# A change to a kernel

A Trainium2 kernel in Tile. Each change is traced through the code before it is run; then its result is given, and at the end why.

## The inputs

From the reference program:

~~~python
D_MODEL = 1024
BATCH = 1
SEQ = 256
DEPTH = 2
N_A_LAYERS = DEPTH // 2
N_B_LAYERS = DEPTH - N_A_LAYERS
D_FF = ((8 * D_MODEL // 3 + 255) // 256) * 256
N_FFN_PER_LAYER = 2
POOL_WINDOWS = (2, 4, 8, 16)
POOL_GROUPS = len(POOL_WINDOWS)
POOL_GROUP_DIM = D_MODEL // POOL_GROUPS
ATTN_GROUPS = ((128, 1), (512, 4), (2048, 16))
N_ATTN_GROUPS = len(ATTN_GROUPS)
HEAD_DIM = 64
HEADS_PER_GROUP = D_MODEL // (2 * HEAD_DIM)
QKV_WIDTH = N_ATTN_GROUPS * HEADS_PER_GROUP * HEAD_DIM
O_WIDTH = HEADS_PER_GROUP * HEAD_DIM
ROPE_THETA = 10000.0
N_NORMS_PER_LAYER = 6
RMS_EPS = 1e-6
NEG_BIG = -1e30
kernel_name = "yoco_pool_dilated_attn_macaron"
_drawn_inputs = setup_inputs
def setup_inputs(seed: int = 0) -> dict:
    key = jax.random.key(seed)
    ks = jax.random.split(key, 16)
    f32 = jnp.float32
    def w(k, shape, fan_in):
        return jax.random.normal(k, shape, f32) * (fan_in ** -0.5)
    x = jax.random.normal(ks[0], (BATCH, SEQ, D_MODEL), f32)
    offset = jax.random.randint(ks[1], (BATCH, 1), 0, 1024, dtype=jnp.int32)
    positions = (jnp.arange(SEQ, dtype=jnp.int32)[None, :] + offset).astype(jnp.int32)
    norm_gain = 1.0 + 0.05 * jax.random.normal(ks[2], (DEPTH, N_NORMS_PER_LAYER, D_MODEL), f32)
    ffn_w_gate = w(ks[3], (DEPTH, N_FFN_PER_LAYER, D_MODEL, D_FF), D_MODEL)
    ffn_w_up = w(ks[4], (DEPTH, N_FFN_PER_LAYER, D_MODEL, D_FF), D_MODEL)
    ffn_w_down = w(ks[5], (DEPTH, N_FFN_PER_LAYER, D_FF, D_MODEL), D_FF)
    pool_w_in = w(ks[6], (N_A_LAYERS, D_MODEL, D_MODEL), D_MODEL)
    pool_w_group = w(ks[7], (N_A_LAYERS, POOL_GROUPS, POOL_GROUP_DIM, POOL_GROUP_DIM), POOL_GROUP_DIM)
    pool_scale = 1.0 + 0.1 * jax.random.normal(ks[8], (N_A_LAYERS, D_MODEL), f32)
    pool_w_out = w(ks[9], (N_A_LAYERS, D_MODEL, D_MODEL), D_MODEL)
    kv_norm_gain = 1.0 + 0.05 * jax.random.normal(ks[10], (D_MODEL,), f32)
    w_k = w(ks[11], (D_MODEL, QKV_WIDTH), D_MODEL)
    w_v = w(ks[12], (D_MODEL, QKV_WIDTH), D_MODEL)
    attn_w_q = w(ks[13], (N_B_LAYERS, D_MODEL, QKV_WIDTH), D_MODEL)
    attn_w_o = w(ks[14], (N_B_LAYERS, O_WIDTH, D_MODEL), O_WIDTH)
    return {
        "x": x, "positions": positions, "norm_gain": norm_gain,
        "ffn_w_gate": ffn_w_gate, "ffn_w_up": ffn_w_up, "ffn_w_down": ffn_w_down,
        "pool_w_in": pool_w_in, "pool_w_group": pool_w_group, "pool_scale": pool_scale,
        "pool_w_out": pool_w_out, "kv_norm_gain": kv_norm_gain, "w_k": w_k, "w_v": w_v,
        "attn_w_q": attn_w_q, "attn_w_o": attn_w_o,
    }
def setup_inputs(seed=0):
    import zlib
    import numpy as np
    out = dict(_drawn_inputs(seed))
    spreads = {}
    factors = {}
    for name, (base, spread) in spreads.items():
        noise = np.random.default_rng([zlib.crc32(name.encode()), seed]).standard_normal(out[name].shape)
        drawn = base * np.exp(spread * noise) if base else spread * noise
        out[name] = __import__('jax').numpy.asarray(drawn.astype(out[name].dtype))
    for name, factor in factors.items():
        out[name] = (out[name] * factor).astype(out[name].dtype)
    return out
~~~

## The kernel

This version passes the check below. Parts that the changes do not touch are left out, as marked.

~~~python
import math
from contextlib import ExitStack, nullcontext
import numpy as np
import concourse.bass as bass
import concourse.tile as tile
from concourse import mybir
from concourse._compat import with_exitstack
from concourse.masks import make_identity
F32 = mybir.dt.float32
F32R = mybir.dt.float32r
BF16 = mybir.dt.bfloat16
I32 = mybir.dt.int32
AF = mybir.ActivationFunctionType
ALU = mybir.AluOpType
PSUM = bass.MemoryType.PSUM
P = 128
S = 256
D = 1024
FF = 2816
NF = FF // P
KC = D // P
POOL_WINDOWS = (2, 4, 8, 16)
NG = 5
TAIL = 6
DMA_SUMS = (2, 3)
WARM = 64
EPS = 1e-6
MAGIC = 12582912.0
SIN_MAX = 3.1415925
def two_pi_parts():
    parts, rest = [], 2.0 * math.pi
    for _ in range(4):
        e = math.floor(math.log2(abs(rest)))
        q = 2.0 ** (e - 7)
        c = math.floor(rest / q) * q
        parts.append(c)
        rest -= c
    return parts
@with_exitstack
def trunk_kernel(ctx: ExitStack, tc: tile.TileContext, x, pos, gains, pscale, ws, wq, invf, amask, pmat, icnt, out):
    nc = tc.nc
    cp = ctx.enter_context(tc.tile_pool(name="cp", bufs=1))
    rawp = ctx.enter_context(tc.tile_pool(name="rawp", bufs=3))
    xyp = ctx.enter_context(tc.tile_pool(name="xyp", bufs=2))
    hlp = ctx.enter_context(tc.tile_pool(name="hlp", bufs=6))
    atp = ctx.enter_context(tc.tile_pool(name="atp", bufs=2))
    s8p = ctx.enter_context(tc.tile_pool(name="s8p", bufs=5))
    s4p = ctx.enter_context(tc.tile_pool(name="s4p", bufs=1))
    gp = ctx.enter_context(tc.tile_pool(name="gp", bufs=1))
    sc4 = ctx.enter_context(tc.tile_pool(name="sc4", bufs=2))
    sc2 = ctx.enter_context(tc.tile_pool(name="sc2", bufs=7))
    sc1 = ctx.enter_context(tc.tile_pool(name="sc1", bufs=1))
    st = ctx.enter_context(tc.tile_pool(name="st", bufs=4))
    accp = ctx.enter_context(tc.tile_pool(name="accp", bufs=4, space=PSUM))
    gup = ctx.enter_context(tc.tile_pool(name="gup", bufs=2, space=PSUM))
    tpp = ctx.enter_context(tc.tile_pool(name="tpp", bufs=2, space=PSUM))
    h = [cp.tile([P, D], F32, name=f"h{i}") for i in range(2)]
    for k in range(2):
        nc.sync.dma_start(h[0][:, k * 512 : (k + 1) * 512], x[0:P, k * 512 : (k + 1) * 512])
    first_units = []
    ident = cp.tile([P, P], F32, name="ident")
    make_identity(nc, ident)
    nhalf = cp.tile([P, 1], F32, name="nhalf")
    nc.gpsimd.memset(nhalf, -0.5)
    zeros = cp.tile([P, P], BF16, name="zeros")
    nc.vector.memset(zeros, 0.0)
    warm = gup.tile([P, 512], F32, tag="gu", name="warm")
    for _ in range(WARM):
        nc.tensor.matmul(warm[:, 0:P], zeros, zeros, start=True, stop=True)
    block_no = [0]
    last = {}
    def load_raw(pool=rawp, tag="raw", raw=None, at=None):
        b = block_no[0]
        raw = pool.tile([P, 2, 1024], F32, tag=tag, name=f"{tag}{b}") if raw is None else raw
        for k in range(2) if at is None else (at,):
            last["dma"] = nc.sync.dma_start(raw[:, k], ws[b, :, k * 1024 : (k + 1) * 1024])
        block_no[0] += at != 0
        return raw
    def parts(raw, k, n=1024, xy=False):
        pool, tag = (xyp, "xy") if xy else (hlp, "hl")
        hl = pool.tile([P, 2, 1024], F32R, tag=tag, name="hl")
        nc.scalar.copy(hl[:, 0, :n], raw[:, k, :n])
        last["dve"] = nc.vector.tensor_sub(hl[:, 1, :n], raw[:, k, :n], hl[:, 0, :n])
        return hl[:, 0], hl[:, 1]
    def form(raw):
        hi, lo = [hlp.tile([P, 2, 1024], F32R, tag="hl", name=f"hl_{z}") for z in ("hi", "lo")]
        nc.scalar.copy(hi, raw)
        last["dve"] = nc.vector.tensor_sub(lo, raw, hi)
        return [(hi[:, k], lo[:, k]) for k in range(2)]
    def load_units(n, xy=False):
        units = []
        for b in range(n // 2):
            raw = load_raw()
            units += [parts(raw, k, xy=xy and b == 0) for k in range(2)]
        return units
    def load_form():
        return form(load_raw())
    def load_q_raw(pr, b):
        raw = rawp.tile([P, 2, 1024], F32, tag="raw", name=f"rawq{pr}{b}")
        nc.sync.dma_start(raw[:, :, :768], wq[pr * 2 + b])
        return raw
    def mm(o, l, r, start, stop):
        nc.tensor.matmul(o, l, r, start=start, stop=stop)
    def proj_mm(o, aT, i, units, n, nk=8, only=None):
        per = nk // len(units)
        for q, u in enumerate(units):
            if only is not None and q != only:
                continue
            for k in range(per):
                kc = q * per + k
                lo, hi = k * n, (k + 1) * n
                t = slice(i * P, (i + 1) * P)
                mm(o, aT[:, 0, kc, t], u[0][:, lo:hi], kc == 0, False)
                mm(o, aT[:, 0, kc, t], u[1][:, lo:hi], False, False)
                mm(o, aT[:, 1, kc, t], u[0][:, lo:hi], False, kc == nk - 1)
    def row_mm(f, l_hi, l_lo, u, first, last):
        mm(f[0], l_hi, u[0][:, 0:512], first, False)
        mm(f[1], l_hi, u[0][:, 512:1024], first, False)
        mm(f[0], l_hi, u[1][:, 0:512], False, False)
        mm(f[1], l_hi, u[1][:, 512:1024], False, False)
        mm(f[0], l_lo, u[0][:, 0:512], False, last)
        mm(f[1], l_lo, u[0][:, 512:1024], False, last)
    def half_mm(f, k, l_hi, l_lo, u, first, last):
        n = slice(k * 512, (k + 1) * 512)
        mm(f[k], l_hi, u[0][:, n], first, False)
        mm(f[k], l_hi, u[1][:, n], False, False)
        mm(f[k], l_lo, u[0][:, n], False, last)
    def in_turn(key):
        return tc.issue_after(last[key].ins) if key in last else nullcontext()
    def load_gain(idx, tag):
        g = gp.tile([P, D], F32, tag=tag, name=f"gain_{tag}_{idx}")
        for k in range(2):
            c = slice(k * 512, (k + 1) * 512)
            with in_turn("dma"):
                nc.sync.dma_start(g[:, c], gains[idx : idx + 1, c].to_broadcast([P, 512]))
        return g
    def rstd_of(halves, name):
        ss = st.tile([P, 2], F32, tag="ss", name=f"ss_{name}")
        for k in range(2):
            jk = sc1.tile([P, 512], BF16, tag="junk", bufs=1, name=f"jk_{name}{k}")
            nc.scalar.activation(jk, halves[k], AF.Square, scale=1.0 / 32.0, accum_out=ss[:, k : k + 1])
        ms = st.tile([P, 1], F32, tag="ms", name=f"ms_{name}")
        nc.vector.scalar_tensor_tensor(ms, ss[:, 0:1], EPS, ss[:, 1:2], op0=ALU.add, op1=ALU.add)
        rs = st.tile([P, 1], F32, tag="rs", name=f"rs_{name}")
        nc.gpsimd.tensor_tensor(rs, ms, nhalf, op=ALU.pow)
        return rs
    def post(i, f, gain, half, name, done=None):
        rs = rstd_of(f, f"p{name}{i}")
        y = sc4.tile([P, D], F32, tag="y", name=f"y_{name}{i}")
        for k in range(2):
            c = slice(k * 512, (k + 1) * 512)
            if half:
                nc.vector.scalar_tensor_tensor(y[:, c], f[k], 0.5, gain[:, c], op0=ALU.mult, op1=ALU.mult)
            else:
                nc.vector.tensor_mul(y[:, c], f[k], gain[:, c])
        for k in range(2):
            c = slice(k * 512, (k + 1) * 512)
            nc.vector.scalar_tensor_tensor(h[i][:, c], y[:, c], rs, h[i][:, c], op0=ALU.mult, op1=ALU.add)
            if done is not None:
                done(i, c)
    def transposed(i, src, dst, name, sums=None):
        for b in range(2):
            tp = tpp.tile([P, 4, P], F32, tag="tp", name=f"tp_{name}{i}{b}")
            for c in range(4):
                k = b * 4 + c
                nc.tensor.transpose(tp[:, c], src[:, k * P : (k + 1) * P], ident)
            d = dst[:, :, b * 4 : b * 4 + 4, i * P : (i + 1) * P]
            nc.scalar.copy(d[:, 0], tp)
            nc.vector.tensor_sub(d[:, 1], tp, d[:, 0])
            if sums is not None:
                sums.tp[i, b] = tp
    class Sums:
        def __init__(self, name):
            self.name = name
            self.out = atp.tile([P, 4, 2, 4, P], F32R, tag="aT", name=f"S_{name}")
            self.a, self.tp = {}, {}
        def tmp(self, k):
            return sc2.tile([P, 4, P], F32, tag="w2", name=f"sum_{self.name}{k}")
        def add(self, i):
            for b in range(2):
                self.add_half(i, b, self.tp.pop((i, b)))
        def add_half(self, i, b, tp):
            a = self.a
            if (i, b) != (1, 1):
# ... lines 185 to 190 left out
            if (i, b) == (1, 1):
                nc.vector.tensor_sub(a[1, 0], tp, a[1, 0])
                self.parts(0, a[1, 0])
                nc.vector.scalar_tensor_tensor(a[0, 0], a[0, 0], -1.0, a[1, 0], op0=ALU.mult, op1=ALU.subtract)
                self.parts(1, a[0, 0])
                nc.vector.scalar_tensor_tensor(a[0, 1], a[0, 1], -1.0, a[0, 0], op0=ALU.mult, op1=ALU.subtract)
                self.parts(3, a[0, 1])
        def parts(self, k, src):
            nc.scalar.copy(self.out[:, k, 0], src)
            nc.vector.tensor_sub(self.out[:, k, 1], src, self.out[:, k, 0])
    def row_rstd(i, name):
        return rstd_of([h[i][:, 0:512], h[i][:, 512:1024]], f"q{name}{i}")
    def norm(i, gain, name, rs=None, split=True):
        rs = row_rstd(i, name) if rs is None else rs
        y = sc4.tile([P, D], F32, tag="y", name=f"n_{name}{i}")
        for k in range(2):
            c = slice(k * 512, (k + 1) * 512)
            nc.vector.tensor_mul(y[:, c], h[i][:, c], gain[:, c])
        nc.vector.tensor_scalar_mul(y[:, 0:512], y[:, 0:512], rs)
        if split:
            nc.scalar.mul(y[:, 512:1024], y[:, 512:1024], rs)
        else:
            nc.vector.tensor_scalar_mul(y[:, 512:1024], y[:, 512:1024], rs)
        return y
    def pre(i, gain, aT, name):
        transposed(i, norm(i, gain, name), aT, name)
    def new_aT(name):
        return atp.tile([P, 2, KC, S], F32R, tag="aT", name=f"aT_{name}")
    def acc_pair(name):
        return [accp.tile([P, 512], F32, tag="acc", name=f"acc_{name}{k}") for k in range(2)]
    def ffn(n, aT, sums, boundary, middle=None, late=None):
        h2 = [s8p.tile([P, 2, 4, S], F32R, tag="s8", name=f"h2_{n}_{c}") for c in range(NG)]
        h2.append(s4p.tile([P, 2, 2, S], F32R, tag="s4", name=f"h2_{n}_{NG}"))
        act, prod = {}, {}
        def temp(name):
            return sc2.tile([P, 512], F32, tag="w2", name=f"{name}_{n}")
        def gate(c, i, g):
            w = g.shape[-1]
            act[c, i] = temp(f"s{c}{i}")
            nc.scalar.activation(act[c, i][:, :w], g, AF.Silu)
        def up(c, i, u):
            w = u.shape[-1]
            prod[c, i] = temp(f"m{c}{i}")
            nc.vector.tensor_mul(prod[c, i][:, :w], u, act[c, i][:, :w])
        def turn(c, i, nt=4):
            tp = tpp.tile([P, 4, P], F32, tag="tp", name=f"htp_{n}_{c}{i}")
            for k in range(nt):
                nc.tensor.transpose(tp[:, k], prod[c, i][:, k * P : (k + 1) * P], ident)
            d = h2[c][:, :, :nt, i * P : (i + 1) * P]
            nc.scalar.copy(d[:, 0], tp[:, :nt])
            nc.vector.tensor_sub(d[:, 1], tp[:, :nt], d[:, 0])
        def both(ps, units, qs=range(4)):
            for q in qs:
                for i in range(2):
                    proj_mm(ps[i], aT, i, units, 512, only=q)
        def bank():
            return accp.tile([P, 512], F32, tag="acc", name=f"st{n}")
        def product(ps, a, units, start):
            for k in range(4):
                u = [z[:, (k % 2) * 512 : (k % 2) * 512 + 512] for z in units[k // 2]]
# ... lines 251 to 259 left out
        def plain(i, j):
            return lambda z, k: aT[:, z, j * 4 + k, i * P : (i + 1) * P]
        def summed(s):
            return lambda z, k: sums.out[:, s, z, k]
        def add(dst, src, k):
            if k in DMA_SUMS:
                nc.gpsimd.dma_start(dst, src, accum_op=ALU.add)
            else:
                nc.vector.tensor_add(dst, dst, src)
        def pair(c, turns):
            g = [gup.tile([P, 512], F32, tag="gu", name=f"g_{n}_{c}{i}") for i in range(2)]
            us = load_form()
            both(g, us + us, (0,))
            turns[0]()
            both(g, us + us, (1,))
            x, y = [load_raw(xyp, "xy") for _ in range(2)]
            px = bank()
            product(px, plain(0, 0), form(x), True)
            p1 = temp("p1")
            nc.scalar.copy(p1, px)
            turns[1]()
            z = load_raw()
            add(x, y, 0)
            py = bank()
            product(py, summed(0), form(x), True)
            p5 = temp("p5")
            nc.scalar.copy(p5, py)
            us = load_form()
            both(g, us + us, (2, 3))
            for i in range(2):
                gate(c + 1, i, g[i])
            add(x, z, 1)
            product(px, summed(1), form(x), False)
            u1 = temp("u1")
            nc.scalar.copy(u1, px)
            product(py, summed(3), form(z), False)
            c01 = temp("c01")
            nc.vector.scalar_tensor_tensor(c01, py, -1.0, u1, op0=ALU.mult, op1=ALU.subtract)
            add(y, z, 2)
            g = [gup.tile([P, 512], F32, tag="gu", name=f"u_{n}_{c}{i}") for i in range(2)]
            us = load_form()
            both(g, us + us, (0, 1))
            product(px, summed(2), form(y), False)
            c11 = temp("c11")
            nc.vector.scalar_tensor_tensor(c11, px, -1.0, p5, op0=ALU.mult, op1=ALU.subtract)
            w = load_raw()
            pz = bank()
            product(pz, plain(0, 1), form(w), True)
            nc.vector.tensor_add(p1, pz, p1)
            gate(c, 0, p1)
            up(c, 0, c01)
            add(x, w, 3)
            product(px, plain(1, 1), form(x), False)
            gate(c, 1, px)
            up(c, 1, c11)
            us = load_form()
            both(g, us + us, (2,))
            turn(c, 0)
            both(g, us + us, (3,))
            for i in range(2):
                up(c + 1, i, g[i])
        units = first_units + (load_units(4) if first_units else load_units(8, True))
        first_units[:] = []
        gu = [acc_pair(f"b{n}{i}") for i in range(2)]
        if n == 0:
            for z in range(2):
                both([gu[0][z], gu[1][z]], units[z * 4 : z * 4 + 4])
        for i in range(2):
            if n > 0:
                proj_mm(gu[i][0], aT, i, units[:4], 512)
                proj_mm(gu[i][1], aT, i, units[4:], 512)
            gate(0, i, gu[i][0])
            up(0, i, gu[i][1])
        pair(1, [lambda: turn(0, 0), lambda: turn(0, 1)])
        if middle is not None:
            middle()
        def turns12():
            turn(1, 1)
            turn(2, 0)
        pair(3, [turns12, lambda: turn(2, 1)])
        units = load_units(4)
        ps = [gup.tile([P, 512], F32, tag="gu", name=f"g_{n}_{NG}{i}") for i in range(2)]
# ... lines 342 to 355 left out
        def down(c, i, u):
            d = h2[c // 4][:, :, c % 4, i * P : (i + 1) * P]
            row_mm(f[i], d[:, 0], d[:, 1], u, c == 0, c == NF - 1)
# ... lines 359 to 366 left out
        for i in range(2):
            if i == 0 or n == 3:
                for k in range(2):
                    for t in range(TAIL):
                        c = NF - TAIL + t
                        d = h2[c // 4][:, :, c % 4, i * P : (i + 1) * P]
                        half_mm(f[i], k, d[:, 0], d[:, 1], tail[t], c == 0, c == NF - 1)
            else:
                for t in range(TAIL):
                    down(NF - TAIL + t, i, tail[t])
            boundary(i, f[i])
    class Bound:
        def __init__(self, n, post_idx, half, pre_idx, sums=False):
            self.n, self.half, self.idx = n, half, (post_idx, pre_idx)
            self.want, self.sums = sums, None
        def prepare(self):
            self.gpost = load_gain(self.idx[0], "post")
            self.gpre = load_gain(self.idx[1], "pre")
            self.aT = new_aT(self.n)
            self.sums = Sums(self.n) if self.want else None
        def first(self, i, f):
            post(i, f, self.gpost, self.half, self.n)
        def second(self, i):
            self.y = norm(i, self.gpre, self.n)
        def third(self, i):
            transposed(i, self.y, self.aT, self.n, self.sums)
            if self.sums is not None:
                self.sums.add(i)
        def __call__(self, i, f):
            self.first(i, f)
            self.second(i)
            self.third(i)
    gpre = load_gain(0, "pre")
    aT = new_aT("x")
    sums = Sums("x")
    with tc.manual_schedule(engines={mybir.EngineType.DVE, mybir.EngineType.Activation}):
        y = norm(0, gpre, "x")
        raws = [load_raw(at=0)]
        first_units += [parts(raws[0], 0, xy=True)]
        nc.sync.dma_start(h[1], x[P:, :])
        transposed(0, y, aT, "x", sums)
        rs = row_rstd(1, "x")
        load_raw(at=1, raw=raws[0])
        first_units += [parts(raws[0], 1, xy=True)]
        y = norm(1, gpre, "x", rs, False)
        raws.append(load_raw())
        first_units += [parts(raws[1], 0)]
        transposed(1, y, aT, "x", sums)
        first_units += [parts(raws[1], 1)]
    for i in range(2):
        sums.add(i)
    pi32 = cp.tile([P, 2], I32, name="pi32")
    ivf = cp.tile([P, 32], F32, name="ivf")
    posf = cp.tile([P, 2], F32, name="posf")
    ang = cp.tile([P, 2, 32], F32, name="ang")
    nt = cp.tile([P, 2, 32], F32, name="nt")
    ctab = cp.tile([P, 2, 2, 32], F32, name="ctab")
    stab = cp.tile([P, 2, 2, 32], F32, name="stab")
    wr = cp.tile([P, 2, 32], F32, name="wr")
    def rope_tables():
        with in_turn("dma"), in_turn("dve"):
# ... lines 428 to 441 left out
            nc.vector.tensor_scalar(ang, ang, SIN_MAX, -SIN_MAX, op0=ALU.min, op1=ALU.max)
            nc.scalar.activation(ctab[:, :, 0], nt, AF.Sin)
            nc.scalar.activation(stab[:, :, 1], ang, AF.Sin)
            nc.vector.tensor_copy(ctab[:, :, 1], ctab[:, :, 0])
            nc.vector.tensor_scalar_mul(stab[:, :, 0], stab[:, :, 1], -1.0)
    go = Bound("f00", 1, True, 2)
    ffn(0, aT, sums, go, rope_tables)
    aT = go.aT
    go = Bound("m0", 3, False, 4, True)
    go.prepare()
    psc = cp.tile([P, KC], F32, name="psc")
    with in_turn("dma"):
        nc.sync.dma_start(psc, pscale.rearrange("(k p) -> p k", p=P))
    ic = s4p.tile([P, 4, S], F32, tag="s4", name="ic")
    with in_turn("dma"):
        nc.sync.dma_start(ic, icnt.to_broadcast([P, 4, S]))
    pm = s8p.tile([P, 2, 4, S], F32R, tag="s8", name="pm")
    raw = rawp.tile([P, 2, 1024], F32, tag="raw", name="rawpm")
    for si in range(2):
        nc.sync.dma_start(raw[:, si], pmat[si])
    nc.vector.tensor_copy(pm, raw.rearrange("p u (g t) -> p u g t", g=4))
    u_hl = [s8p.tile([P, 2, D], F32R, tag="s8", name=f"u{i}") for i in range(2)]
    units = load_units(8, True)
    uu = [acc_pair(f"u{i}") for i in range(2)]
    def u_proj(i, n):
        proj_mm(uu[i][n], aT, i, units[n * 4 : n * 4 + 4], 512)
        d = u_hl[i][:, :, n * 512 : (n + 1) * 512]
        nc.scalar.copy(d[:, 0], uu[i][n])
        nc.vector.tensor_sub(d[:, 1], uu[i][n], d[:, 0])
    yT = [s8p.tile([P, 2, 4, S], F32R, tag="s8", name=f"yT{k}") for k in range(2)]
    wg = []
    ph = [None] * 4
    def pooled(g):
        pp = gup.tile([P, 2, S], F32, tag="gu", name=f"pp{g}")
        for c in range(2):
            w = slice(g * 256 + c * P, g * 256 + (c + 1) * P)
            mm(pp[:, c], u_hl[0][:, 0, w], pm[:, 0, g], True, False)
            mm(pp[:, c], u_hl[0][:, 1, w], pm[:, 0, g], False, False)
            mm(pp[:, c], u_hl[1][:, 0, w], pm[:, 1, g], False, False)
            mm(pp[:, c], u_hl[1][:, 1, w], pm[:, 1, g], False, True)
        pf = sc2.tile([P, 2, S], F32, tag="w2", name=f"pf{g}")
        nc.vector.tensor_mul(pf, pp, ic[:, g : g + 1, :].to_broadcast([P, 2, S]))
        ph[g] = sc4.tile([P, 2, 2, S], F32R, tag="y", name=f"ph{g}")
        nc.scalar.copy(ph[g][:, 0], pf)
        nc.vector.tensor_sub(ph[g][:, 1], pf, ph[g][:, 0])
    def grouped(g):
        yp = gup.tile([P, 2, S], F32, tag="gu", name=f"yp{g}")
# ... lines 489 to 496 left out
        for m in range(2):
            k = g * 2 + m
            d = yT[k // 4][:, :, k % 4, :]
            nc.scalar.mul(d[:, 0], yp[:, m], psc[:, k : k + 1])
            nc.vector.scalar_tensor_tensor(
                d[:, 1], yp[:, m], psc[:, k : k + 1], d[:, 0].bitcast(F32), op0=ALU.mult, op1=ALU.subtract
            )
    u_proj(0, 0)
    u_proj(0, 1)
    u_proj(1, 0)
    wg += load_units(2)
    pooled(0)
    pooled(1)
    u_proj(1, 1)
    grouped(0)
    grouped(1)
# ... lines 513 to 517 left out
    units = load_units(8, True)
    def wout(k, i):
        d = yT[k // 4][:, :, k % 4, i * P : (i + 1) * P]
        row_mm(f[i], d[:, 0], d[:, 1], units[k], k == 0, k == 7)
# ... lines 522 to 524 left out
    for i in range(2):
        if i == 0:
            for n in range(2):
                for k in range(8 - TAIL, 8):
                    d = yT[k // 4][:, :, k % 4, i * P : (i + 1) * P]
                    half_mm(f[i], n, d[:, 0], d[:, 1], units[k], k == 0, k == 7)
        else:
            for k in range(8 - TAIL, 8):
                wout(k, i)
        go(i, f[i])
    prev, go = go, Bound("f01", 5, True, 6, True)
    ffn(1, prev.aT, prev.sums, go)
    hk = []
    def kv_input():
        kvgain = load_gain(12, "post")
        hk.append(new_aT("hk"))
        for i in range(2):
            with in_turn("dve"):
                y = norm(i, kvgain, "kv")
            transposed(i, y, hk[0], "kv")
    prev, go = go, Bound("f10", 7, True, 8)
    ffn(2, prev.aT, prev.sums, go, None, kv_input)
    hkT = hk[0]
    aT = go.aT
    go = Bound("m1", 9, False, 10, True)
    go.prepare()
    def rope(src, i, nh, name):
        r = sc2.tile([P, nh, 2, 32], F32, tag="w2", name=f"ra_{name}")
        b = sc2.tile([P, nh, 2, 32], F32, tag="w2", name=f"rb_{name}")
        s4 = src.rearrange("p (h two d) -> p h two d", two=2, d=32)
        c4 = ctab[:, i : i + 1].to_broadcast([P, nh, 2, 32])
        nc.vector.tensor_mul(r, s4, c4)
        for z in range(2):
            sz = stab[:, i, z : z + 1].to_broadcast([P, nh, 32])
            nc.vector.tensor_mul(b[:, :, z], s4[:, :, 1 - z], sz)
        nc.vector.tensor_add(r, r, b)
        return r.rearrange("p h two d -> p (h two d)")
    kv0 = s8p.tile([P, 2, 4, S], F32, tag="s8", name="kv0")
    kv1 = s8p.tile([P, 2, 4, S], F32, tag="s8", name="kv1")
    kv2 = s8p.tile([P, 2, 4, S], F32, tag="s8", name="kv2")
    kT = [kv0[:, 0], kv0[:, 1], kv1[:, 0]]
    vt = [t.rearrange("p c s -> p (c s)").rearrange("p (i n) -> p i n", i=2) for t in (kv1[:, 1], kv2[:, 0], kv2[:, 1])]
    for g in range(3):
        units = load_units(4, g % 2 == 0)
        for i in range(2):
            ps = gup.tile([P, 512], F32, tag="gu", name=f"kp{g}{i}")
            proj_mm(ps, hkT, i, units, 512)
            r = rope(ps, i, 8, f"k{g}{i}")
            tp = tpp.tile([P, 4, P], F32, tag="tp", name=f"ktp{g}{i}")
            for c in range(4):
                nc.tensor.transpose(tp[:, c], r[:, c * P : (c + 1) * P], ident)
            nc.scalar.copy(kT[g][:, :, i * P : (i + 1) * P], tp)
    for g in range(3):
        units = load_units(4, g % 2 == 1)
        for i in range(2):
            ps = gup.tile([P, 512], F32, tag="gu", name=f"vp{g}{i}")
            proj_mm(ps, hkT, i, units, 512)
            nc.scalar.copy(vt[g][:, i], ps)
    qx = [s8p.tile([P, 2, 1024], F32, tag="s8", name=f"qT{k}") for k in range(2)]
    qx.append(s4p.tile([P, 2, 512], F32, tag="s4", name="qT2"))
    qT = [qx[g // 2][:, g % 2].rearrange("p (r s) -> p r s", r=4) for g in range(3)]
    q01 = qx[0].rearrange("p g (r s) -> p g r s", r=4)
    am = qx[2][:, 0].bitcast(BF16).rearrange("p (i k) -> p i k", i=2)
    pTt = [t.rearrange("p (c t) -> p c t", c=4) for t in (qx[1][:, 1, 0:512], qx[1][:, 1, 512:1024])]
    nc.gpsimd.dma_start(am, amask.rearrange("i p k -> p i k"))
    sc, probs, pT, vo = {}, {}, {}, {}
    oT, acc_f = [None, None], [None, None]
    qp, qr = {}, {}
    def score_mm(pr, i, pool=accp, tag="acc"):
        q = [t[:, pr] for t in qT]
        t = slice(i * P, (i + 1) * P)
        b = [pool.tile([P, 512], F32, tag=tag, name=f"sc{i}_{pr}{e}") for e in range(2)]
# ... lines 597 to 602 left out
    def masked(pr, i, e):
        p = sc2.tile([P, 512], F32, tag="w2", name=f"p{i}_{pr}{e}")
        nm = st.tile([P, 1], F32, tag="nm", name=f"nm{i}_{pr}{e}")
        nc.vector.tensor_tensor_reduce(
            p, sc[pr, i][e], am[:, i], -0.125, 3.0e38, op0=ALU.add, op1=ALU.min, accum_out=nm
        )
        probs[pr, i, e] = p, nm
    def exped(pr, i, e):
        p, nm = probs[pr, i, e]
        den = st.tile([P, 1], F32, tag="den", name=f"den{i}_{pr}{e}")
        nc.scalar.activation(p, p, AF.Exp, bias=nm, scale=-1.0, accum_out=den)
        probs[pr, i, e] = p, den
    def over_sum(pr, i, e):
        p, den = probs[pr, i, e]
        rd = st.tile([P, 1], F32, tag="rd", name=f"rd{i}_{pr}{e}")
        nc.vector.reciprocal(rd, den)
        nc.vector.tensor_scalar_mul(p, p, rd)
    def p_turn(pr, i):
        for e in range(2):
            tp = tpp.tile([P, 4, P], F32, tag="tp", name=f"ptp{i}_{pr}{e}")
            for c in range(4):
                nc.tensor.transpose(tp[:, c], probs[pr, i, e][0][:, c * P : (c + 1) * P], ident)
            pT[pr, i, e] = tp
    def p_copy(pr, i, e):
        nc.scalar.copy(pTt[e], pT[pr, i, e])
    def value_mm(pr, i):
        if oT[i] is None:
            oT[i] = sc4.tile([P, 2, 4, P], F32R, tag="y", name=f"oT{i}")
        ob = gup.tile([P, 512], F32, tag="gu", name=f"ob{i}_{pr}")
        for c, (g, j) in enumerate(((0, 0), (0, 1), (1, i), (2, i))):
            for e in range(2):
                n = slice((2 * pr + e) * 64, (2 * pr + e) * 64 + 64)
                mm(ob[e * 64 : e * 64 + 64, 0:P], vt[g][:, j, n], pTt[e][:, c], c == 0, c == 3)
        nc.scalar.copy(oT[i][:, 0, pr], ob[:, 0:P])
        nc.vector.tensor_sub(oT[i][:, 1, pr], ob[:, 0:P], oT[i][:, 0, pr])
    def o_proj(i, *chunks):
        if chunks[0] == 0:
            acc_f[i] = acc_pair(f"o{i}")
        for k in chunks:
            row_mm(acc_f[i], oT[i][:, 0, k], oT[i][:, 1, k], units[k], k == 0, k == 3)
    def q_proj(pr, i, half, units):
        if half == 0:
            qp[i] = accp.tile([P, 512], F32, tag="acc", name=f"qp{pr}{i}")
        for q in (2 * half, 2 * half + 1):
            proj_mm(qp[i][:, :384], aT, i, units, 384, only=q)
    def q_rope(pr, i):
        qr[pr, i] = rope(qp[i][:, :384], i, 6, f"q{pr}{i}")
    def q_turn(pr, i):
        tp = gup.tile([P, 4, P], F32, tag="gu", name=f"qtp{pr}{i}")
# ... lines 652 to 656 left out
    raws = []
    def next_raw(b):
        raws.append(load_q_raw(b // 2, b % 2) if b < 8 else load_raw())
    def high(b):
        z = []
        for k in range(2):
            pool, tag = (xyp, "xy") if b in (0, 4) else (hlp, "hl")
            hl = pool.tile([P, 2, 1024], F32R, tag=tag, name="hl")
# ... lines 665 to 668 left out
    def low(z):
        for hl, b, k, n in z:
            nc.vector.tensor_sub(hl[:, 1, :n], raws[b][:, k, :n], hl[:, 0, :n])
        return [(hl[:, 0], hl[:, 1]) for hl, *_ in z]
    def between(b, q, new, old):
        z = high(b)
        if b < 9:
# ... lines 676 to 696 left out
        engines={mybir.EngineType.PE, mybir.EngineType.DVE, mybir.EngineType.Activation}
    ):
        for b in range(3):
            next_raw(b)
        units = low(high(0)) + low(high(1))
# ... lines 702 to 716 left out
        raw = load_raw()
# ... lines 718 to 721 left out
        raw = load_raw()
# ... lines 723 to 737 left out
        o_proj(0, 3)
        go.first(0, acc_f[0])
        p_turn(3, 1)
        p_copy(3, 1, 0)
        p_copy(3, 1, 1)
        o_proj(1, 2)
        value_mm(3, 1)
        go.second(0)
        o_proj(1, 3)
    go.third(0)
    go(1, acc_f[1])
    def store(i, c):
        nc.sync.dma_start(out[i * P : (i + 1) * P, c], h[i][:, c])
    class Finish:
        def prepare(self):
            self.gpost = load_gain(11, "post")
        def __call__(self, i, f):
            post(i, f, self.gpost, True, "end", store)
    ffn(3, go.aT, go.sums, Finish())
def token_order():
    return np.array(sorted(range(S), key=lambda t: (t % 4, t % 16, t)))
def attention_mask(order):
    m = np.full((2, P, 512), -1e30, dtype=np.float32)
    for i in range(2):
        q = order[i * P : (i + 1) * P][:, None]
        k = order[None, :]
        m[i, :, 0:256][(k <= q) & (k >= q - 128)] = 0.0
        k = order[i * P : (i + 1) * P][None, :]
        m[i, :, 256:384][(k <= q) & (k % 4 == q % 4)] = 0.0
        m[i, :, 384:512][(k <= q) & (k % 16 == q % 16)] = 0.0
    return m
# ... lines 769 to 778 left out
def weight_stream(i):
    gate, up, down = i["ffn_w_gate"], i["ffn_w_up"], i["ffn_w_down"]
    units = []
    def cols(w, lo, n):
        a = w[:, lo : lo + n].reshape(4, 2, P, n).transpose(0, 2, 1, 3).reshape(4, P, 2 * n)
        units.append(a)
    def ffn(layer, j):
        g, u = gate[layer, j], up[layer, j]
        def both(c):
            n = slice(c * 512, c * 512 + 512)
            blocks = []
            for w in (g[:, n], u[:, n]):
                a = w.reshape(2, 2, 2, P, 512).transpose(0, 1, 3, 2, 4).reshape(2, 2, P, 1024)
                blocks.append(a)
            return blocks
        cols(g, 0, 512)
        cols(u, 0, 512)
        for c in (1, 3):
            (x, w), (y, z) = both(c)
            sg, su = both(c + 1)
            units.extend([sg[0], x, y, z, sg[1], su[0], w, su[1]])
        cols(np.concatenate([gate[layer, j][:, NG * 512 :], up[layer, j][:, NG * 512 :]], axis=1), 0, 512)
        units.append(down[layer, j].reshape(NF, P, D))
# ... lines 802 to 820 left out
def kernel(**inputs):
# ... lines 822 to 828 left out
    gains = np.concatenate([i["norm_gain"].reshape(12, D), i["kv_norm_gain"].reshape(1, D)])
# ... lines 830 to 844 left out
    args = [
        nc.dram_tensor(f"in_{k}", a.shape, mybir.dt.from_np(a.dtype), kind="ExternalInput").ap()
        for k, a in arrays.items()
    ]
    args.append(nc.dram_tensor("out_0_dram", (S, D), F32, kind="ExternalOutput").ap())
# ... lines 850 to 857 left out
~~~

## The check

Each version is built for the chip and then run in the instruction-level simulator with its race detector on. The run must end, and the outputs must be finite and agree with the reference within bounds. A version can fail by a data race, a semaphore race, a deadlock, NaN or inf, wrong values, a read of memory that it has not written, or a refusal by the build. The simulator fills memory that was never written with NaN and refuses most reads of bytes that still belong to an earlier tile. Tile gives a tile its slot at its first write; tiles of one tag take their slots in the order in which the code first writes them, while other ready work may be reordered; a deadlock over slots is found when the kernel is built.

## Change 1, to the kernel above

~~~diff
--- before.py
+++ after.py
@@ -22,8 +22,10 @@
 POOL_WINDOWS = (2, 4, 8, 16)
 NG = 5
 TAIL = 6
+TURN_0, TURN_1 = 3, 0
 DMA_SUMS = (2, 3)
-WARM = 64
+WARM = 26
+FILL = 4
 EPS = 1e-6
 MAGIC = 12582912.0
 SIN_MAX = 3.1415925
@@ -65,8 +67,12 @@
     zeros = cp.tile([P, P], BF16, name="zeros")
     nc.vector.memset(zeros, 0.0)
     warm = gup.tile([P, 512], F32, tag="gu", name="warm")
-    for _ in range(WARM):
-        nc.tensor.matmul(warm[:, 0:P], zeros, zeros, start=True, stop=True)
+    def keep_warm(n):
+        for _ in range(n):
+            nc.tensor.matmul(warm[:, 0:P], zeros, zeros, start=True, stop=True)
+    keep_warm(WARM)
+    gfirst = gp.tile([P, D], F32, tag="pre", name="gain_first")
+    nc.sync.dma_start(gfirst[0:1], gains[0:1])
     block_no = [0]
     last = {}
     def load_raw(pool=rawp, tag="raw", raw=None, at=None):
@@ -99,8 +105,13 @@
         raw = rawp.tile([P, 2, 1024], F32, tag="raw", name=f"rawq{pr}{b}")
         nc.sync.dma_start(raw[:, :, :768], wq[pr * 2 + b])
         return raw
+    waiting = []
     def mm(o, l, r, start, stop):
-        nc.tensor.matmul(o, l, r, start=start, stop=stop)
+        last["mm"] = nc.tensor.matmul(o, l, r, start=start, stop=stop)
+    def run_waiting():
+        while waiting:
+            with tc.issue_after(last["mm"].ins):
+                waiting.pop(0)()
     def proj_mm(o, aT, i, units, n, nk=8, only=None):
         per = nk // len(units)
         for q, u in enumerate(units):
@@ -134,14 +145,17 @@
             with in_turn("dma"):
                 nc.sync.dma_start(g[:, c], gains[idx : idx + 1, c].to_broadcast([P, 512]))
         return g
-    def rstd_of(halves, name):
+    def mean_square(halves, name):
         ss = st.tile([P, 2], F32, tag="ss", name=f"ss_{name}")
         for k in range(2):
             jk = sc1.tile([P, 512], BF16, tag="junk", bufs=1, name=f"jk_{name}{k}")
             nc.scalar.activation(jk, halves[k], AF.Square, scale=1.0 / 32.0, accum_out=ss[:, k : k + 1])
         ms = st.tile([P, 1], F32, tag="ms", name=f"ms_{name}")
         nc.vector.scalar_tensor_tensor(ms, ss[:, 0:1], EPS, ss[:, 1:2], op0=ALU.add, op1=ALU.add)
-        rs = st.tile([P, 1], F32, tag="rs", name=f"rs_{name}")
+        return ms
+    def rstd_of(halves, name, rs=None):
+        ms = mean_square(halves, name)
+        rs = st.tile([P, 1], F32, tag="rs", name=f"rs_{name}") if rs is None else rs
         nc.gpsimd.tensor_tensor(rs, ms, nhalf, op=ALU.pow)
         return rs
     def post(i, f, gain, half, name, done=None):
@@ -157,7 +171,8 @@
             c = slice(k * 512, (k + 1) * 512)
             nc.vector.scalar_tensor_tensor(h[i][:, c], y[:, c], rs, h[i][:, c], op0=ALU.mult, op1=ALU.add)
             if done is not None:
-                done(i, c)
+                done(i, c, y)
+        return y
     def transposed(i, src, dst, name, sums=None):
         for b in range(2):
             tp = tpp.tile([P, 4, P], F32, tag="tp", name=f"tp_{name}{i}{b}")
@@ -198,27 +213,19 @@
         def parts(self, k, src):
             nc.scalar.copy(self.out[:, k, 0], src)
             nc.vector.tensor_sub(self.out[:, k, 1], src, self.out[:, k, 0])
-    def row_rstd(i, name):
-        return rstd_of([h[i][:, 0:512], h[i][:, 512:1024]], f"q{name}{i}")
-    def norm(i, gain, name, rs=None, split=True):
-        rs = row_rstd(i, name) if rs is None else rs
+    def h_halves(i):
+        return [h[i][:, 0:512], h[i][:, 512:1024]]
+    def norm(i, gain, name, rs):
         y = sc4.tile([P, D], F32, tag="y", name=f"n_{name}{i}")
         for k in range(2):
             c = slice(k * 512, (k + 1) * 512)
-            nc.vector.tensor_mul(y[:, c], h[i][:, c], gain[:, c])
-        nc.vector.tensor_scalar_mul(y[:, 0:512], y[:, 0:512], rs)
-        if split:
-            nc.scalar.mul(y[:, 512:1024], y[:, 512:1024], rs)
-        else:
-            nc.vector.tensor_scalar_mul(y[:, 512:1024], y[:, 512:1024], rs)
+            nc.vector.scalar_tensor_tensor(y[:, c], h[i][:, c], rs, gain[:, c], op0=ALU.mult, op1=ALU.mult)
         return y
-    def pre(i, gain, aT, name):
-        transposed(i, norm(i, gain, name), aT, name)
     def new_aT(name):
         return atp.tile([P, 2, KC, S], F32R, tag="aT", name=f"aT_{name}")
     def acc_pair(name):
         return [accp.tile([P, 512], F32, tag="acc", name=f"acc_{name}{k}") for k in range(2)]
-    def ffn(n, aT, sums, boundary, middle=None, late=None):
+    def ffn(n, aT, sums, boundary, middle=None, late=None, q=None):
         h2 = [s8p.tile([P, 2, 4, S], F32R, tag="s8", name=f"h2_{n}_{c}") for c in range(NG)]
         h2.append(s4p.tile([P, 2, 2, S], F32R, tag="s4", name=f"h2_{n}_{NG}"))
         act, prod = {}, {}
@@ -227,11 +234,16 @@
         def gate(c, i, g):
             w = g.shape[-1]
             act[c, i] = temp(f"s{c}{i}")
-            nc.scalar.activation(act[c, i][:, :w], g, AF.Silu)
+            nc.scalar.activation(act[c, i][:, :w], g, AF.Silu, scale=1.0 if q is None else q[:, i : i + 1])
         def up(c, i, u):
             w = u.shape[-1]
             prod[c, i] = temp(f"m{c}{i}")
-            nc.vector.tensor_mul(prod[c, i][:, :w], u, act[c, i][:, :w])
+            if q is None:
+                nc.vector.tensor_mul(prod[c, i][:, :w], u, act[c, i][:, :w])
+            else:
+                nc.vector.scalar_tensor_tensor(
+                    prod[c, i][:, :w], u, q[:, i : i + 1], act[c, i][:, :w], op0=ALU.mult, op1=ALU.mult
+                )
         def turn(c, i, nt=4):
             tp = tpp.tile([P, 4, P], F32, tag="tp", name=f"htp_{n}_{c}{i}")
             for k in range(nt):
@@ -318,16 +330,19 @@
             both(g, us + us, (3,))
             for i in range(2):
                 up(c + 1, i, g[i])
-        units = first_units + (load_units(4) if first_units else load_units(8, True))
-        first_units[:] = []
-        gu = [acc_pair(f"b{n}{i}") for i in range(2)]
         if n == 0:
-            for z in range(2):
-                both([gu[0][z], gu[1][z]], units[z * 4 : z * 4 + 4])
+            gu = opening()
+        else:
+            units = first_units + (load_units(4) if first_units else load_units(8, True))
+            first_units[:] = []
+            gu = [acc_pair(f"b{n}{i}") for i in range(2)]
         for i in range(2):
             if n > 0:
                 proj_mm(gu[i][0], aT, i, units[:4], 512)
-                proj_mm(gu[i][1], aT, i, units[4:], 512)
+                for j in range(4):
+                    proj_mm(gu[i][1], aT, i, units[4:], 512, only=j)
+                    if j == TURN_1:
+                        run_waiting()
             gate(0, i, gu[i][0])
             up(0, i, gu[i][1])
         pair(1, [lambda: turn(0, 0), lambda: turn(0, 1)])
@@ -374,47 +389,143 @@
             else:
                 for t in range(TAIL):
                     down(NF - TAIL + t, i, tail[t])
+                    if t == TURN_0:
+                        run_waiting()
             boundary(i, f[i])
     class Bound:
-        def __init__(self, n, post_idx, half, pre_idx, sums=False):
-            self.n, self.half, self.idx = n, half, (post_idx, pre_idx)
+        def __init__(self, n, post_idx, half, pre_idx, r, sums=False):
+            self.n, self.half, self.idx, self.old = n, half, (post_idx, pre_idx), r
             self.want, self.sums = sums, None
+            self.q = cp.tile([P, 2], F32, name=f"q_{n}")
+            self.r = cp.tile([P, 2], F32, name=f"r_{n}")
         def prepare(self):
             self.gpost = load_gain(self.idx[0], "post")
             self.gpre = load_gain(self.idx[1], "pre")
             self.aT = new_aT(self.n)
             self.sums = Sums(self.n) if self.want else None
         def first(self, i, f):
-            post(i, f, self.gpost, self.half, self.n)
+            def scaled(i, c, y):
+                nc.vector.scalar_tensor_tensor(
+                    y[:, c], h[i][:, c], self.old[:, i : i + 1], self.gpre[:, c], op0=ALU.mult, op1=ALU.mult
+                )
+            self.y = post(i, f, self.gpost, self.half, self.n, scaled)
         def second(self, i):
-            self.y = norm(i, self.gpre, self.n)
+            transposed(i, self.y, self.aT, self.n, self.sums)
         def third(self, i):
-            transposed(i, self.y, self.aT, self.n, self.sums)
+            z, old = slice(i, i + 1), self.old[:, i : i + 1]
+            ms = mean_square(h_halves(i), f"q{self.n}{i}")
+            nc.vector.scalar_tensor_tensor(ms, ms, old, old, op0=ALU.mult, op1=ALU.mult)
+            nc.gpsimd.tensor_tensor(self.q[:, z], ms, nhalf, op=ALU.pow)
+            nc.gpsimd.tensor_mul(self.r[:, z], self.q[:, z], old)
             if self.sums is not None:
                 self.sums.add(i)
         def __call__(self, i, f):
             self.first(i, f)
-            self.second(i)
-            self.third(i)
-    gpre = load_gain(0, "pre")
+            def rest():
+                self.second(i)
+                self.third(i)
+            waiting.append(rest)
+    rx = cp.tile([P, 2], F32, name="r_x")
     aT = new_aT("x")
     sums = Sums("x")
-    with tc.manual_schedule(engines={mybir.EngineType.DVE, mybir.EngineType.Activation}):
-        y = norm(0, gpre, "x")
-        raws = [load_raw(at=0)]
-        first_units += [parts(raws[0], 0, xy=True)]
-        nc.sync.dma_start(h[1], x[P:, :])
-        transposed(0, y, aT, "x", sums)
-        rs = row_rstd(1, "x")
-        load_raw(at=1, raw=raws[0])
-        first_units += [parts(raws[0], 1, xy=True)]
-        y = norm(1, gpre, "x", rs, False)
-        raws.append(load_raw())
-        first_units += [parts(raws[1], 0)]
-        transposed(1, y, aT, "x", sums)
-        first_units += [parts(raws[1], 1)]
-    for i in range(2):
-        sums.add(i)
+    def opening():
+        ones = sc2.tile([P, 512], F32, tag="w2", name="ones")
+        nc.gpsimd.memset(ones[0:1, 0:P], 1.0)
+        gb = [accp.tile([P, 512], F32, tag="acc", name=f"gain_x{k}") for k in range(2)]
+        raws, units = [], []
+        banks = [accp.tile([P, 512], F32, tag="acc", name=f"acc_b0{k}") for k in range(4)]
+        gu = [banks[0::2], banks[1::2]]
+        def mean_square_x(i):
+            ss = st.tile([P, 2], F32, tag="ss", name=f"ss_x{i}")
+            for k in range(2):
+                c = slice(k * 512, (k + 1) * 512)
+                jk = sc1.tile([P, 512], BF16, tag="junk", bufs=1, name=f"jk_x{i}{k}")
+                if i == 1 or k == 0:
+                    nc.scalar.activation(jk, h[i][:, c], AF.Square, scale=1.0 / 32.0, accum_out=ss[:, k : k + 1])
+                else:
+                    y = sc2.tile([P, 512], F32, tag="w2", name="sq_x")
+                    nc.vector.tensor_tensor_reduce(
+                        y, h[i][:, c], h[i][:, c], 1.0 / 1024.0, 0.0, op0=ALU.mult, op1=ALU.add, accum_out=ss[:, 1:2]
+                    )
+            ms = st.tile([P, 1], F32, tag="ms", name=f"ms_x{i}")
+            nc.vector.scalar_tensor_tensor(ms, ss[:, 0:1], EPS, ss[:, 1:2], op0=ALU.add, op1=ALU.add)
+            return ms
+        def rstd_x(i):
+            rs = rx[:, i : i + 1]
+            nc.gpsimd.tensor_tensor(rs, mean_square_x(i), nhalf, op=ALU.pow)
+            return rs
+        def rows(i, rs):
+            y = sc4.tile([P, D], F32, tag="y", name=f"n_x{i}")
+            for k in range(2):
+                c = slice(k * 512, (k + 1) * 512)
+                nc.vector.scalar_tensor_tensor(y[:, c], h[i][:, c], rs, gb[k], op0=ALU.mult, op1=ALU.mult)
+            return y
+        def turn_x(i, b, y):
+            tp = tpp.tile([P, 4, P], F32, tag="tp", name=f"tp_x{i}{b}")
+            for c in range(4):
+                k = b * 4 + c
+                nc.tensor.transpose(tp[:, c], y[:, k * P : (k + 1) * P], ident)
+            sums.tp[i, b] = tp
+        def parts_x(i, b):
+            d = aT[:, :, b * 4 : b * 4 + 4, i * P : (i + 1) * P]
+            nc.scalar.copy(d[:, 0], sums.tp[i, b])
+            nc.vector.tensor_sub(d[:, 1], sums.tp[i, b], d[:, 0])
+        def unit(j):
+            units.append(parts(raws[j // 2], j % 2, xy=j < 2))
+        def products(i, j):
+            o, u, t = gu[i][j // 4], units[j], slice(i * P, (i + 1) * P)
+            for z, k, v in ((0, 0, 0), (1, 0, 0), (0, 1, 0), (1, 1, 0), (0, 0, 1), (0, 1, 1)):
+                kc = j % 4 * 2 + k
+                r = u[v][:, k * 512 : (k + 1) * 512]
+                mm(o, aT[:, z, kc, t], r, j % 4 == 0 and (z, k, v) == (0, 0, 0), j % 4 == 3 and (k, v) == (1, 1))
+        with tc.manual_schedule(
+            engines={
+                mybir.EngineType.PE,
+                mybir.EngineType.DVE,
+                mybir.EngineType.Activation,
+                mybir.EngineType.SP,
+            }
+        ):
+            raws.append(load_raw())
+            nc.sync.dma_start(h[1], x[P:, :])
+            raws.extend(load_raw() for _ in range(2))
+            for k in range(2):
+                mm(gb[k], ones[0:1, 0:P], gfirst[0:1, k * 512 : (k + 1) * 512], True, True)
+            rs = rstd_x(0)
+            y = rows(0, rs)
+            turn_x(0, 0, y)
+            parts_x(0, 0)
+            turn_x(0, 1, y)
+            unit(0)
+            parts_x(0, 1)
+            keep_warm(FILL)
+            products(0, 0)
+            unit(1)
+            keep_warm(FILL)
+            products(0, 1)
+            keep_warm(FILL)
+            rs = rstd_x(1)
+            unit(2)
+            y = rows(1, rs)
+            sums.add(0)
+            unit(3)
+            raws.append(load_raw())
+            products(0, 2)
+            turn_x(1, 0, y)
+            parts_x(1, 0)
+            turn_x(1, 1, y)
+            parts_x(1, 1)
+            products(0, 3)
+            unit(4)
+            for j in range(4):
+                products(1, j)
+            for j in range(5, 8):
+                unit(j)
+            for i in range(2):
+                for j in range(4, 8):
+                    products(i, j)
+        sums.add(1)
+        return gu
     pi32 = cp.tile([P, 2], I32, name="pi32")
     ivf = cp.tile([P, 32], F32, name="ivf")
     posf = cp.tile([P, 2], F32, name="posf")
@@ -444,10 +555,10 @@
             nc.scalar.activation(stab[:, :, 1], ang, AF.Sin)
             nc.vector.tensor_copy(ctab[:, :, 1], ctab[:, :, 0])
             nc.vector.tensor_scalar_mul(stab[:, :, 0], stab[:, :, 1], -1.0)
-    go = Bound("f00", 1, True, 2)
+    go = Bound("f00", 1, True, 2, rx)
     ffn(0, aT, sums, go, rope_tables)
-    aT = go.aT
-    go = Bound("m0", 3, False, 4, True)
+    aT, qu = go.aT, go.q
+    go = Bound("m0", 3, False, 4, go.r, True)
     go.prepare()
     psc = cp.tile([P, KC], F32, name="psc")
     with in_turn("dma"):
@@ -463,11 +574,16 @@
     u_hl = [s8p.tile([P, 2, D], F32R, tag="s8", name=f"u{i}") for i in range(2)]
     units = load_units(8, True)
     uu = [acc_pair(f"u{i}") for i in range(2)]
-    def u_proj(i, n):
-        proj_mm(uu[i][n], aT, i, units[n * 4 : n * 4 + 4], 512)
+    def u_proj(i, n, turn=False):
+        for q in range(4):
+            proj_mm(uu[i][n], aT, i, units[n * 4 : n * 4 + 4], 512, only=q)
+            if turn and q == TURN_1:
+                run_waiting()
         d = u_hl[i][:, :, n * 512 : (n + 1) * 512]
-        nc.scalar.copy(d[:, 0], uu[i][n])
-        nc.vector.tensor_sub(d[:, 1], uu[i][n], d[:, 0])
+        nc.scalar.mul(d[:, 0], uu[i][n], qu[:, i : i + 1])
+        nc.vector.scalar_tensor_tensor(
+            d[:, 1], uu[i][n], qu[:, i : i + 1], d[:, 0].bitcast(F32), op0=ALU.mult, op1=ALU.subtract
+        )
     yT = [s8p.tile([P, 2, 4, S], F32R, tag="s8", name=f"yT{k}") for k in range(2)]
     wg = []
     ph = [None] * 4
@@ -502,7 +618,7 @@
                 d[:, 1], yp[:, m], psc[:, k : k + 1], d[:, 0].bitcast(F32), op0=ALU.mult, op1=ALU.subtract
             )
     u_proj(0, 0)
-    u_proj(0, 1)
+    u_proj(0, 1, True)
     u_proj(1, 0)
     wg += load_units(2)
     pooled(0)
@@ -531,22 +647,24 @@
         else:
             for k in range(8 - TAIL, 8):
                 wout(k, i)
+                if k == 8 - TAIL + TURN_0:
+                    run_waiting()
         go(i, f[i])
-    prev, go = go, Bound("f01", 5, True, 6, True)
-    ffn(1, prev.aT, prev.sums, go)
+    prev, go = go, Bound("f01", 5, True, 6, go.r, True)
+    ffn(1, prev.aT, prev.sums, go, q=prev.q)
     hk = []
     def kv_input():
         kvgain = load_gain(12, "post")
         hk.append(new_aT("hk"))
         for i in range(2):
             with in_turn("dve"):
-                y = norm(i, kvgain, "kv")
+                y = norm(i, kvgain, "kv", prev.r[:, i : i + 1])
             transposed(i, y, hk[0], "kv")
-    prev, go = go, Bound("f10", 7, True, 8)
-    ffn(2, prev.aT, prev.sums, go, None, kv_input)
+    prev, go = go, Bound("f10", 7, True, 8, go.r)
+    ffn(2, prev.aT, prev.sums, go, None, kv_input, prev.q)
     hkT = hk[0]
-    aT = go.aT
-    go = Bound("m1", 9, False, 10, True)
+    aT, qu = go.aT, go.q
+    go = Bound("m1", 9, False, 10, go.r, True)
     go.prepare()
     def rope(src, i, nh, name):
         r = sc2.tile([P, nh, 2, 32], F32, tag="w2", name=f"ra_{name}")
@@ -568,7 +686,10 @@
         units = load_units(4, g % 2 == 0)
         for i in range(2):
             ps = gup.tile([P, 512], F32, tag="gu", name=f"kp{g}{i}")
-            proj_mm(ps, hkT, i, units, 512)
+            for q in range(4):
+                proj_mm(ps, hkT, i, units, 512, only=q)
+                if i == 1 and q == TURN_1:
+                    run_waiting()
             r = rope(ps, i, 8, f"k{g}{i}")
             tp = tpp.tile([P, 4, P], F32, tag="tp", name=f"ktp{g}{i}")
             for c in range(4):
@@ -580,6 +701,9 @@
             ps = gup.tile([P, 512], F32, tag="gu", name=f"vp{g}{i}")
             proj_mm(ps, hkT, i, units, 512)
             nc.scalar.copy(vt[g][:, i], ps)
+    for i in range(2):
+        for t in (ctab, stab):
+            nc.vector.tensor_scalar_mul(t[:, i], t[:, i], qu[:, i : i + 1])
     qx = [s8p.tile([P, 2, 1024], F32, tag="s8", name=f"qT{k}") for k in range(2)]
     qx.append(s4p.tile([P, 2, 512], F32, tag="s4", name="qT2"))
     qT = [qx[g // 2][:, g % 2].rearrange("p (r s) -> p r s", r=4) for g in range(3)]
@@ -742,18 +866,18 @@
         p_copy(3, 1, 1)
         o_proj(1, 2)
         value_mm(3, 1)
+        o_proj(1, 3)
         go.second(0)
-        o_proj(1, 3)
     go.third(0)
     go(1, acc_f[1])
-    def store(i, c):
+    def store(i, c, y):
         nc.sync.dma_start(out[i * P : (i + 1) * P, c], h[i][:, c])
     class Finish:
         def prepare(self):
             self.gpost = load_gain(11, "post")
         def __call__(self, i, f):
             post(i, f, self.gpost, True, "end", store)
-    ffn(3, go.aT, go.sums, Finish())
+    ffn(3, go.aT, go.sums, Finish(), q=go.q)
 def token_order():
     return np.array(sorted(range(S), key=lambda t: (t % 4, t % 16, t)))
 def attention_mask(order):
~~~

### Trace

**Step 1. The diff, hunk by hunk.**
- Constants: `TURN_0, TURN_1 = 3, 0`, `WARM = 26`, `FILL = 4`.
- `keep_warm` writes the `warm` bank (tag `gu`); `gfirst` takes tag `pre`, with row 0 loaded by SP.
- `mm` records `last["mm"]`; `run_waiting` drains a list of closures under `issue_after`.
- `mean_square` is split from `rstd_of`; `post` passes y to `done` and returns it.
- `norm` takes `rs` and uses one fused operation per half.
- `gate` and `up` take a per-row factor `q`; `ffn` calls `opening()` when n is 0.
- `Bound` gains `q` and `r` tiles (cp), the old factor, and a deferred `rest`.
- `opening` holds the x norm and first products: tags `acc`, `tp`, `y`, `w2`, `xy`, `hl`, `raw`.
- `u_proj`, k projection, w-out loop and attention tail get deferral points; `ctab` and `stab` are scaled by `qu`; `store` takes y.

**Step 2. Is the delayed normalization algebraically right?** `scaled` writes y = h·old·gpre. `third` forms ms = (mean h² + EPS)·old², then q = ms^-0.5 = rstd/old, and r = q·old = rstd. So y·q is the normed row. Users: `gate` has `scale=q[:, i:i+1]`, `up` multiplies by q, and `u_proj` multiplies both its high and low part by `qu`. Q gets it through `ctab` and `stab`, and rope is linear. The sums mix row blocks 0 and 1, but each output reaching `gate(c, 0, p1)` or `gate(c, 1, px)` is again a product of one row block, so a row factor applied there is exact algebra. K was roped with the tables before the scaling in program order, and Tile orders that write after read. The kv norm uses `prev.r` of f01, the rstd of the h it reads.

**Step 3. Are `q` and `r` written before use?** f00 row 0: `rest` is appended at boundary 0 and run in row 1's tail at t = 3. Row 1: run in `u_proj(0, 1, True)` after q = 0, while `u_proj(0, 0)` reads row 0 only; `u_proj(1, 0)` comes later. m0: row 0 at k = 2 + 3 = 5 of row 1, row 1 in `ffn(1)` after the first quarter of `gu[0][1]`, before `gate(0, 1)`. f01: the same in `ffn(2)`, before `late`. f10: row 1 in the k loop at g = 0, i = 1, q = 0; `qu` is read after the v loop. m1: row 0 by `second` and `third`, row 1 in `ffn(3)`. `Finish` appends nothing, so the list ends empty. Every writer precedes its reader in the code.

**Step 4. Does `go.prepare()` for m0 overwrite gains a pending `rest` needs?** Tags `post` and `pre` have one slot. `rest` reads `self.y`, `self.aT`, `self.old` and h; `gpre` is read only in `scaled`, inside `first`. Nothing pending holds a gain.

**Step 5. Opening: PSUM slots.** `acc` has 4 slots and six tiles are asked for. First writes: gb0, gb1, then `products(0,0)` to banks[0], `products(1,0)` to banks[1], `products(0,4)` to banks[2], `products(1,4)` to banks[3]. The first four fill the slots. banks[2] and banks[3] need gb released; gb's last read is `rows(1, rs)`, which precedes them in the code. No cycle. `gu = [banks[0::2], banks[1::2]]` gives row 0 banks 0 and 2, row 1 banks 1 and 3: gate then up, as `gate(0, i, gu[i][0])` expects.

**Step 6. `tp` with 2 slots.** x00 and x01 stay until `sums.add(0)`, placed before `turn_x(1, 0)`. x10 and x11 stay until `sums.add(1)`, before `pair`'s first `turn`. `add_half` is partly left out; its printed call passes both halves once. The four manual engines follow one program order, so every data wait points backward; a slot wait does too where the holder's last access is written before the new tile's first write, as for `tp` here.

**Step 7. Other opening slots.** `raw`: three loads, the fourth after `unit(3)`, when raws[0] has been read by units 0 and 1. `xy` takes j = 0, 1; `hl` takes j = 2 to 7, exactly 6. `w2` holds `ones`, `sq_x` and the sum tiles within 7. `warm` keeps one of two `gu` slots until the last fill; `pair` asks for two only afterwards.

**Step 8. Opening: values.** Blocks for unit j hold kc = 2j and 2j+1, matching `kc = j % 4 * 2 + k`. The six triples are hi·hi, lo·hi and hi·lo for each k. Start holds only at j%4 = 0 with (0,0,0), stop only at j%4 = 3 with (0,1,1). Each group has its own bank, so the zero-region clearing the Trainium skill describes on its PSUM page touches no other group; the fills clear only `warm`. `tensor_tensor_reduce` follows the `masked` argument order: h·h, times 1/1024, summed from 0, equal to Square with scale 1/32.

**Step 9. Unwritten bytes?** `ones[0:1, 0:P]` is memset and only that is read; `gfirst[0:1]` is loaded and only row 0 is read. The K = 1 product fills all 128 partitions of gb. `ss[:, 1:2]` for row 0 is written by the Vector reduction. aT columns 4 and 5 for `products(0, 2)` come from `parts_x(0, 1)`, earlier. An unused `jk` tile takes no slot.

**Step 10. Operand legality.** `rows` has one PSUM input, gb; `up` one, u; the new GpSimd operations read only SBUF. That keeps the Vector limit of one PSUM tensor and the GpSimd bar on PSUM.

**Step 11. Tag `y` (2 slots) in attention.** oT0 and oT1 hold both. `go.first(0)` follows `o_proj(0, 3)`, which frees oT0. That y now lives until `second`, after `o_proj(1, 3)`, which frees oT1 for row 1's post. Elsewhere row 0's y is consumed before boundary 1, and `ph` tiles come after the pending f00 row. Tag `aT`: hk and f10 finish before aT_m1's first write. Both fit.

**Step 12. SBUF.** Pools other than cp and st: 16+24+48+32+40+4+8+8+14+1 = 195 KiB = 199680. cp before: 11008 with 32-byte padding. st: 6 tags × 4 × 32 = 768. Eleven new tiles × 32 = 352. Total 211808, under about 208 KiB (224 − 16 KiB).

**Step 13. `issue_after` cycle?** `last["mm"]` is always an earlier matmul, which no waiting closure feeds. Left-out lines (`product`, the ffn tail, `rope_tables`) remain unread.

**Step 14. Weighing.** No fault was reached. The riskiest new access is banks[2] reusing gb's slot; `y = rows(1, rs)` ahead of `products(i, j)` for j ≥ 4 closes it. A pass is the forecast; the remaining risk lies in hidden lines and the tight space.

Verdict before the run: it passes the check (chance of passing: 82 in 100).

### Result

The version passed the check. It also gave the right result on a Trainium2 chip.

## Why change 1 passed

A near version deadlocked:

~~~text
DeadlockException: Deadlock detected!
Tile xy127_6483 (needed by I-6484, InstDMACopy from kernel.py::82) is waiting for a slot of tag 'xy' of pool 'xyp' (bufs=2); all of that tag's slots are held by hl_6055, hl_6058.
Tile hl_6293 (needed by I-6294, InstTensorCopy from kernel.py::88) is waiting for a slot of tag 'hl' (without tag= or offset=, a tile's tag is its name) of pool 'hlp' (bufs=6); all of that tag's slots are held by hl_6006, hl_6137, hl_6140, hl_6281, hl_6284, hl_6290.
Tile n_m10_6187 (needed by I-6188, InstTensorScalarPtr from kernel.py::410) is waiting for a slot of tag 'y' of pool 'sc4' (bufs=2); all of that tag's slots are held by oT1_5702, y_m10_6183.
[cut]
~~~

From that version to this one:

~~~diff
--- before.py
+++ after.py
@@ -172,5 +172,6 @@
             nc.vector.scalar_tensor_tensor(h[i][:, c], y[:, c], rs, h[i][:, c], op0=ALU.mult, op1=ALU.add)
             if done is not None:
-                done(i, c)
+                done(i, c, y)
+        return y
     def transposed(i, src, dst, name, sums=None):
         for b in range(2):
@@ -404,14 +405,11 @@
             self.sums = Sums(self.n) if self.want else None
         def first(self, i, f):
-            self.y = []
-            def scaled(i, c):
-                if not self.y:
-                    self.y.append(sc4.tile([P, D], F32, tag="y", name=f"n_{self.n}{i}"))
+            def scaled(i, c, y):
                 nc.vector.scalar_tensor_tensor(
-                    self.y[0][:, c], h[i][:, c], self.old[:, i : i + 1], self.gpre[:, c], op0=ALU.mult, op1=ALU.mult
+                    y[:, c], h[i][:, c], self.old[:, i : i + 1], self.gpre[:, c], op0=ALU.mult, op1=ALU.mult
                 )
-            post(i, f, self.gpost, self.half, self.n, scaled)
+            self.y = post(i, f, self.gpost, self.half, self.n, scaled)
         def second(self, i):
-            transposed(i, self.y[0], self.aT, self.n, self.sums)
+            transposed(i, self.y, self.aT, self.n, self.sums)
         def third(self, i):
             z, old = slice(i, i + 1), self.old[:, i : i + 1]
@@ -873,5 +871,5 @@
     go.third(0)
     go(1, acc_f[1])
-    def store(i, c):
+    def store(i, c, y):
         nc.sync.dma_start(out[i * P : (i + 1) * P, c], h[i][:, c])
     class Finish:
~~~

Most fragile is tag `y` of `sc4`, which has two slots, at the end of the attention block. `o_proj(0, 3)` releases oT0, so `go.first(0)` can write `y_m10`. oT1 keeps the other slot until `o_proj(1, 3)`, which comes after `go.first(0)`.

In the near version `scaled` made a second tile, `n_m10`, while `post` still had the second half of `y_m10` to use. The message names that tile as waiting, with both slots held by `oT1_5702` and `y_m10_6183`.

The code gives the cycle. The DVE write of `n_m10` needs oT1 released. That needs `o_proj(1, 3)`, which needs the oT1 low part that `value_mm(3, 1)` writes with `nc.vector.tensor_sub`. DVE follows a manual order there, and that subtraction comes after `go.first(0)`. The `xy` and `hl` waits are likely downstream of this.

The passing version writes the scaled row back into the same tile with `y[:, c], h[i][:, c], self.old[:, i : i + 1]`. It does so half by half, after the h update has read that half, and `post` returns the tile. No third slot is needed. The deciding rule, tiles of one tag sharing `bufs` slots, shows in the message's `(bufs=2)` line.

The trace in hindsight. Step 11 decided it: oT0 freed before `go.first(0)`, one `y` tile living until `second`, oT1 freed by `o_proj(1, 3)`. It does not spell out that `scaled` reuses `post`'s tile, which is why one slot is enough; step 14 then ranks the `banks[2]` reuse as riskiest, whereas the near version broke at `y`.

Step 8's "2j and 2j+1" holds only for j below 4, since units 4 to 7 start again at kc = 0, as the `j % 4` it quotes says. The space sum recounts to 199680 + 11008 + 768 + 352 = 211808, below about 208 KiB.

Steps resting on left-out lines: 3 (where `late` is called), 6 and 7 (`add_half` and its `w2` tiles), 11 (the last reads of the f10 `aT`), and 13's unread parts. The pass settles the slot and build doubts; the chip result settles the right values there.

To carry over. When a callback inside a helper adds a tile under a tag with two slots, list every tile of that tag still live at each call site. In a manually ordered stretch, check whether the holder's release depends on an instruction later on the same engine than the new tile's first write.
